# A change to a kernel

A Trainium2 kernel in raw Bass. Each change is traced through the code before it is run; then its result is given, and at the end why.

## The inputs

From the reference program:

~~~python
D_MODEL = 1024
BATCH = 1
SEQ = 512
DEPTH = 2
N_A_LAYERS = DEPTH // 2
N_B_LAYERS = DEPTH - N_A_LAYERS
GDN_HEADS = 8
GDN_DK = 128
GDN_DV = 128
GDN_QK_WIDTH = GDN_HEADS * GDN_DK
GDN_V_WIDTH = GDN_HEADS * GDN_DV
GDN_CONV = 4
GDN_CHUNK = 64
GDN_IN_WIDTH = 2 * GDN_QK_WIDTH + 2 * GDN_V_WIDTH + 2 * GDN_HEADS
FOX_HEADS = 16
FOX_HD = 64
FOX_WIDTH = FOX_HEADS * FOX_HD
FOX_QBLOCK = 128
KV_WIDTH = 2 * FOX_WIDTH + FOX_HEADS
D_FF = int(math.ceil(8 * D_MODEL / 3 / 256) * 256)
RMS_EPS = 1e-6
DEPTH_2 = 1
CHUNK = 64
ROPE_THETA = 10000.0
NEG_INF = -1e30
A_HEADS = 8
A_HEAD_DIM = 64
A_WIDTH = A_HEADS * A_HEAD_DIM
IDX_HEADS = 8
IDX_DIM = 64
IDX_ROPE_DIM = 32
TOPK_MAX = 256
SPARSE_Q_BLOCK = 32
B_HEADS = 8
B_NOPE_DIM = 64
B_ROPE_DIM = 32
B_QK_DIM = B_NOPE_DIM + B_ROPE_DIM
B_V_DIM = 64
B_WIDTH = B_HEADS * B_V_DIM
Q_LORA = 384
KV_LORA = 256
DENSE_Q_BLOCK = 128
D_MIX = A_WIDTH + B_WIDTH
_drawn_inputs = setup_inputs
def setup_inputs(seed=0):
    out = dict(first_inputs(seed))
    for name, value in second_inputs(seed + 1).items():
        if name != "x":
            out[name + "_2"] = value
    return out
def setup_inputs(seed=0):
    import zlib
    import numpy as np
    out = dict(_drawn_inputs(seed))
    spreads = {}
    factors = {'norm_gain_2': 8.0,
     'a_q_norm_2': 8.0,
     'a_k_norm_2': 8.0,
     'b_q_latent_norm_2': 8.0,
     'b_kv_latent_norm_2': 8.0,
     'w_uq_2': 2.952,
     'b_q_norm_2': 8.0,
     'b_k_norm_2': 8.0}
    for name, (base, spread) in spreads.items():
        noise = np.random.default_rng([zlib.crc32(name.encode()), seed]).standard_normal(out[name].shape)
        drawn = base * np.exp(spread * noise) if base else spread * noise
        out[name] = __import__('jax').numpy.asarray(drawn.astype(out[name].dtype))
    for name, factor in factors.items():
        out[name] = (out[name] * factor).astype(out[name].dtype)
    return out
~~~

## The kernel

This version passes the check below. Parts that the changes do not touch are left out, as marked.

~~~python
import math
from contextlib import ExitStack
import numpy as np
import concourse.bass as bass
from concourse import mybir
F32 = mybir.dt.float32
F32R = mybir.dt.float32r
ALU = mybir.AluOpType
ACT = mybir.ActivationFunctionType
AX_X = mybir.AxisListType.X
P = 128
D = 1024
SEQ = 512
TT = SEQ // P
KT = D // P
SLOT = 2048
GH, GD = 8, 128
FH, FD = 16, 64
# ... lines 19 to 23 left out
BQ = BN + BR
# ... lines 25 to 27 left out
MAX_NEG = -3.4028234663852886e38
# ... lines 29 to 32 left out
BASE = {}
NSLOT = 0
for _name, _count in STAGES:
    BASE[_name] = NSLOT
# ... lines 37 to 49 left out
KB = 1024
# ... lines 51 to 53 left out
AT_HHI, AT_HLO = 80 * KB, 96 * KB
AT_GAIN = 112 * KB
AT_XN = 120 * KB
AT_JUNK = 128 * KB
AT_ARENA = 132 * KB
def program(nc, x_in, wpack, wba, wf, gains, convw, vecs, consts, masks, out):
    ctx = ExitStack()
    with ctx:
        base = (nc.sbuf_base + 63) // 64 * 64
        def at(name, offset, shape, dt=F32):
            return nc.alloc_sbuf_tensor_at(name, shape, dt, offset=base + offset)
        sems = {}
        def sem(name):
            if name not in sems:
                sems[name] = ctx.enter_context(nc.semaphore(name))
            return sems[name]
# ... lines 70 to 76 left out
        hT_hi = at("hT_hi", AT_HHI, [P, KT, SEQ], F32R)
        hT_lo = at("hT_lo", AT_HLO, [P, KT, SEQ], F32R)
# ... lines 79 to 82 left out
        PS = ctx.enter_context(nc.psum_tensor("PS", [P, 8, 512], F32))
        def const(name):
            a, n = CAT[name]
            return csb[:, a:a + n]
        ident = const("ident")
        ones = const("upto")[:, 128:256]
        small_at = [0]
        def stat(n):
            a = small_at[0]
            small_at[0] += n
            assert small_at[0] <= 2 * KB
            return small[:, a:a + n]
# ... lines 95 to 111 left out
        def low_ready(eng, n, i=0):
            eng.wait_ge(w_lo, 4 * n + 4 + 8 * i)
# ... lines 114 to 125 left out
        class Norm:
            def __init__(self, turn, nth, nth_stat, g, x_ready, same=None, bank=lambda t: 2 * t):
                self.x0, self.s0, self.p0 = TT * nth, TT * nth_stat, 2 * TT * turn
                self.g, self.x_ready, self.same = g, x_ready, same
                self.ss, self.rt, self.r = (stat(TT) for _ in range(3)) if same is None else (None, None, same.r)
                self.T = Turn(turn, lambda t, k: xn[t % 2][:, k * P:(k + 1) * P],
                              lambda eng, t: eng.wait_ge(sem("norm_xn"), self.x0 + t + 1), bank)
# ... lines 133 to 135 left out
            def act_rt(self, t):
                nc.scalar.wait_ge(sem("norm_ss"), self.s0 + t + 1)
                nc.scalar.activation(self.rt[:, t:t + 1], self.ss[:, t:t + 1], ACT.Sqrt, scale=1.0 / D,
                                     bias=epsb[:, :]).then_inc(sem("norm_rt"), 1)
# ... lines 140 to 167 left out
            def dve(self):
                for t in range(0, TT, 2):
                    self.dve_xn(t)
                    self.dve_xn(t + 1)
                    self.T.dve(t)
                    self.T.dve(t + 1)
# ... lines 174 to 189 left out
        class Turn:
            def __init__(self, nth, src, ready, bank=lambda t: 2 * t, order=(0, 1, 2, 3)):
                self.n0, self.src, self.ready, self.bank, self.order = 2 * TT * nth, src, ready, bank, order
            def pe_tile(self, t, before=None):
                self.ready(nc.tensor, t)
                if before:
                    before(nc.tensor, t)
                for half in range(2):
                    for k in range(4):
                        last = nc.tensor.transpose(PS[:, self.bank(t) + half, k * P:(k + 1) * P],
                                                   self.src(t, 4 * half + k), ident)
                    last.then_inc(sem("turn_ps"), 1)
            def pe(self):
                for t in self.order:
                    self.pe_tile(t)
            def act_tile(self, t):
                for half in range(2):
                    nc.scalar.wait_ge(sem("turn_ps"), self.n0 + 2 * self.order.index(t) + half + 1)
                    nc.scalar.activation(hT_hi[:, 4 * half:4 * half + 4, t * P:(t + 1) * P],
                                         PS[:, self.bank(t) + half, :].rearrange("p (k c) -> p k c", k=4),
                                         ACT.Copy).then_inc(sem("turn_hi"), 1)
            def act(self):
                for t in self.order:
                    self.act_tile(t)
            def dve(self, t):
                for half in range(2):
                    nc.vector.wait_ge(sem("turn_hi"), self.n0 + 2 * self.order.index(t) + half + 1)
                    o = (slice(None), slice(4 * half, 4 * half + 4), slice(t * P, (t + 1) * P))
                    nc.vector.tensor_tensor(hT_lo[o], PS[:, self.bank(t) + half, :].rearrange("p (k c) -> p k c", k=4),
                                            hT_hi[o].bitcast(F32), ALU.subtract).then_inc(sem("turn_lo"), 1)
            def tile_done(self, eng, t):
                eng.wait_ge(sem("turn_lo"), self.n0 + 2 * self.order.index(t) + 2)
# ... lines 222 to 229 left out
        class Mix:
            def __init__(self, nth, stage, nslots, g, x_in=None):
                self.x_in = x_in
                self.n0, self.m0 = TT * nth, (TT - 1) * nth
                self.b, self.ns, self.g = BASE[stage], nslots, g
                self.ss, self.rt, self.r = (stat(TT) for _ in range(3))
# ... lines 236 to 240 left out
            def pe_slot(self, n, first, final, lhi, llo, ready=None, tiles=range(TT), piece=False, halves=False, used=None):
# ... lines 242 to 276 left out
            def pe_last(self, slot, turn=None):
                for m, t in ((0, 0), (0, 1), (1, 0), (1, 1), (0, 2), (1, 2), (0, 3)):
                    slot(m, [t])
                if turn:
                    turn.pe_tile(0)
                    turn.pe_tile(1)
                slot(1, [3])
# ... lines 284 to 286 left out
            def act_rt(self, t):
                nc.scalar.wait_ge(sem("mix_ss"), self.n0 + t + 1)
                nc.scalar.activation(self.rt[:, t:t + 1], self.ss[:, t:t + 1], ACT.Sqrt, scale=1.0 / D,
                                     bias=epsb[:, :]).then_inc(sem("mix_rt"), 1)
            def dve_x(self, t):
                v = nc.vector
                v.wait_ge(sem("mix_rt"), self.n0 + t + 1)
                v.reciprocal(self.r[:, t:t + 1], self.rt[:, t:t + 1]).then_inc(dve_step, 1)
# ... lines 295 to 305 left out
                v.tensor_tensor(xt, xt, y, ALU.add).then_inc(sem("mix_x"), 1)
                v.wait_ge(sem("mix_x"), self.n0 + t + 1)
            def x_ready(self, eng, t):
                eng.wait_ge(sem("mix_x"), self.n0 + t + 1)
        CHAIN = ["M0", "M1", "N0", "N1", "M2", "T0", "T1", "N2", "S", "M3", "N3", "T2", "T3"]
        def act_chain(mix, norm, split):
            nc.scalar.activation(warm[:, mix.n0 // TT:mix.n0 // TT + 1], epsb[:, :], ACT.Sqrt).then_inc(sem("warm"), 1)
# ... lines 313 to 328 left out
        N0 = Norm(0, 0, 0, 0, x_loaded)
        GOUT = Mix(0, "gout", 4, 1, lambda eng, t: eng.wait_ge(sem(f"x_in{t}"), 32))
        NF0 = Norm(2, 1, 1, 2, GOUT.x_ready)
        FOUT0 = Mix(1, "fout0", FT // 2, 3)
# ... lines 333 to 341 stand in the diff
                    between()
                for k in range(KT):
                    w = (slice(None), slice(k * 256 + h * P, k * 256 + (h + 1) * P))
# ... lines 345 to 347 left out
                    nc.tensor.matmul(o, whi[q][w], hT_hi[:, k, :], start=(k == 0), stop=False)
                    nc.tensor.matmul(o, whi[q][w], hT_lo[:, k, :], start=False, stop=False)
                    last = nc.tensor.matmul(o, wlo[q][w], hT_hi[:, k, :], start=False, stop=(k == KT - 1))
# ... lines 351 to 412 left out
        def bt(ap, shape):
            return ap.unsqueeze(len(ap.shape)).to_broadcast(shape)
# ... lines 415 to 654 left out
        def quad(b):
            return slice(32 * b, 32 * b + 32)
# ... lines 657 to 691 left out
        def act_pairs(x):
            nc.scalar.wait_ge(sem("l32_p"), x + 1)
            nc.scalar.activation(Pl[:, 16 * x:16 * x + 16, :], PS[:, 6 + x, :].rearrange("p (n j) -> p n j", n=16), ACT.Copy,
                                 scale=-1.0).then_inc(sem("l32_e"), 1)
# ... lines 696 to 721 left out
        def act_corner(c):
            nc.scalar.wait_ge(sem("l64_p"), c + 1)
            nc.scalar.activation(W[HI, GH * c:GH * c + GH, :], PS[HI, 6 + c % 2, :].rearrange("p (n j) -> p n j", n=GH), ACT.Copy,
                                 scale=-1.0).then_inc(sem("l64_e"), 1)
# ... lines 726 to 800 left out
        def pe_scores(c):
            t = nc.tensor
            for hf in range(2):
                if c < TT - 1:
                    gw(t, "kd", c, hf)
                else:
                    gw(t, "o", c - 1, hf)
                if c == 0:
                    t.wait_ge(sem("silu"), NQKV)
                group("QK", 6, hf, lambda h: kT[:, h, ct(c)], lambda h: qT[:, h, ct(c)])
# ... lines 811 to 1206 left out
        class Ffn:
            def __init__(self, l, norm, mix, after):
                self.norm, self.mix, self.next = norm, mix, after
                self.b, self.c = BASE[f"fin{l}"], BASE[f"fout{l}"]
                self.p0, self.h0 = FT * l, NP * l
# ... lines 1212 to 1303 left out
        class Attention:
            def __init__(self, q, k, v, mask, out, by_vector, gate=None, ready=None, parts=False):
                self.q, self.k, self.v, self.mask, self.out = q, k, v, mask, out
                self.by_vector, self.gate, self.ready = by_vector, gate, ready
                self.parts = parts
        class Attend:
            def __init__(self, before, groups, banks, pbuf, ptbuf):
# ... lines 1311 to 1331 left out
            def pe_scores(self, n):
                t = nc.tensor
                g, att, i, h = self.unit(n)
                if n >= 4:
                    t.wait_ge(sem("at_exp"), self.u0 + n - 3)
                t.matmul(PS[:, self.banks[0][n % 4], 0:(i + 1) * P].rearrange("p (j c) -> p j c", c=P), att.q(h, i),
                         att.k(h, 0, i + 1), start=True, stop=True).then_inc(sem("at_score"), 1)
# ... lines 1339 to 1349 left out
            def pe_turn(self, n):
                t = nc.tensor
                g, att, i, h = self.unit(n)
                t.wait_ge(sem("at_exp"), self.u0 + n + 1)
                if n >= 2:
                    self.copied(n - 2)
                for j in range(i + 1):
                    last = t.transpose(PS[:, self.banks[1][n % 2], j * P:(j + 1) * P], self.pbuf[n % 4][:, j * P:(j + 1) * P], ident)
                last.then_inc(sem("at_turned"), 1)
            def pe_values(self, n):
                t = nc.tensor
                g, att, i, h = self.unit(n)
                self.copied(n)
                if h % 8 == 0 and g >= 2:
                    t.wait_ge(sem("at_out"), self.g0 + g - 1)
                c = (h % 8) * 64
                for j in range(i + 1):
                    last = t.matmul(PS[:, self.banks[2][g % 2], c:c + 64], self.ptbuf[n % 4][:, j * P:(j + 1) * P], att.v(h, j),
                                    start=(j == 0), stop=(j == i))
                last.then_inc(sem("at_pv"), 1)
# ... lines 1370 to 1384 left out
            def exp(self, n):
                a = nc.scalar
                g, att, i, h = self.unit(n)
                a.wait_ge(sem("at_max"), self.u0 + n + 1)
                if n >= 4:
                    a.wait_ge(sem("at_turned"), self.u0 + n - 3)
                w, c = (i + 1) * P, 8 * g + h % 8
                a.activation(self.pbuf[n % 4][:, 0:w], PS[:, self.banks[0][n % 4], 0:w], ACT.Exp, bias=self.nm[:, n % 4:n % 4 + 1],
                             scale=-1.0, accum_out=self.rs[:, c:c + 1]).then_inc(sem("at_exp"), 1)
            def copy_ready(self, eng, n):
                eng.wait_ge(sem("at_turned"), self.u0 + n + 1)
                if n >= 4:
                    eng.wait_ge(sem("at_pv"), self.u0 + n - 3)
            def copy_views(self, n):
                w = (self.unit(n)[2] + 1) * P
                return self.ptbuf[n % 4][:, 0:w], PS[:, self.banks[1][n % 2], 0:w]
            def act(self, begun, hooks={}):
                a = nc.scalar
                for m in range(self.macros + 1):
# ... lines 1404 to 1406 left out
                    for n in (2 * m - 2, 2 * m - 1):
                        if n >= 0 and not self.on_v[n]:
                            self.copy_ready(a, n)
                            o, i = self.copy_views(n)
                            a.activation(o, i, ACT.Copy).then_inc(sem("at_pt_a"), 1)
                    if m in hooks:
                        hooks[m]()
            def dve_max(self, n):
                v = nc.vector
                g, att, i, h = self.unit(n)
                v.wait_ge(sem("at_score"), self.u0 + n + 1)
                if att.ready and h % 8 == 0 and i:
                    att.ready(i)
                s = PS[:, self.banks[0][n % 4], 0:(i + 1) * P]
                v.tensor_tensor_reduce(out=s, in0=s, in1=att.mask(i), scale=-1.0, scalar=-MAX_NEG, op0=ALU.add, op1=ALU.min,
                                       accum_out=self.nm[:, n % 4:n % 4 + 1]).then_inc(sem("at_max"), 1)
            def dve_out(self, g):
# ... lines 1424 to 1427 left out
                v.reciprocal(self.ri[:, c], self.rs[:, c]).then_inc(dve_step, 1)
# ... lines 1429 to 1435 left out
                v.tensor_tensor(att.out(g, i, b), o, att.gate(i) if att.gate else r, ALU.mult).then_inc(sem("at_out"), 1)
            def dve(self, begun, hooks={}):
                v = nc.vector
                for m in range(self.macros + 2):
                    for n in (2 * m, 2 * m + 1):
                        if begun <= n < len(self.units):
                            self.dve_max(n)
                    for n in (2 * m - 2, 2 * m - 1):
                        if 0 <= n < len(self.units) and self.on_v[n]:
                            self.copy_ready(v, n)
                            o, i = self.copy_views(n)
                            v.tensor_copy(o, i).then_inc(sem("at_pt_v"), 1)
                    if m in hooks:
                        hooks[m]()
# ... lines 1450 to 1461 stand in the diff
            v.memset(masks[n][:, 0:SEQ - P], 0.0).then_inc(dve_step, 1)
            v.tensor_copy(masks[n][:, SEQ - P:SEQ], const(diagonal)).then_inc(dve_step, 1)
            stepped(2)
# ... lines 1465 to 1508 stand in the diff
            pe_heads("fk")
# ... lines 1510 to 1517 stand in the diff
            tok_slot(b + 3, 4, 4, 512, 0, False, True, tiles=[0], piece=True, turned=2)
            turn_logits(6, 2)
            tok_slot(b + 3, 4, 4, 512, 0, False, True, tiles=[1], done="fv_half", turned=2)
            NQ.T.pe_tile(0)
            t.wait_ge(sem("fna"), 1)
            NQ.T.pe_tile(1)
            tok_slot(b + 3, 4, 4, 512, 0, False, True, tiles=[2, 3], turned=2)
            n = BASE["fq"]
            NQ.T.tile_done(t, 1)
# ... lines 1527 to 1529 left out
            for j in range(TT):
                last = t.matmul(PS[0:16, 5, j * P:SEQ], lf[:, j, :], const("upto")[:, 0:SEQ - j * P], start=(j == 0),
                                stop=(j == TT - 1), skip_group_check=True)
# ... lines 1533 to 1539 stand in the diff
            NQ.T.tile_done(t, 3)
            for m in range(2):
                feat_tile(n + m, 2)
# ... lines 1543 to 1549 stand in the diff
            a.activation(FV[:, :, 0:512], PS[:, 4:8, :], ACT.Copy).then_inc(sem("fv"), 1)
            act_split(b + 3)
            act_split(b + 4)
            a.wait_ge(sem("f_logits"), 1)
            a.activation(logitT[:, :], PS[0:16, 4, :], ACT.Copy).then_inc(sem("logitT"), 1)
            a.wait_ge(sem("fv_half"), 1)
            a.activation(FV[:, 0:2, 512:1024], PS[:, 2:4, :], ACT.Copy).then_inc(sem("fv"), 1)
# ... lines 1557 to 1559 left out
            a.activation(fe[:, :, :], fna[:, :, :], ACT.Exp).then_inc(gate_a, 1)
            a.wait_ge(gate_a, 6)
            a.activation(fln[:, :, :], fe[:, :, :], ACT.Ln, bias=1.0).then_inc(gate_a, 1)
            a.activation(warm[:, 5:6], epsb[:, :], ACT.Exp).then_inc(sem("warm"), 1)
            a.wait_ge(w_used, b + 4)
# ... lines 1565 to 1583 stand in the diff
            v.wait_ge(sem("logits"), 2)
            v.tensor_tensor(fl[:, :, :], PS[:, 6, 0:64].rearrange("p (t h) -> p t h", t=TT), rows(bfg, TT),
                            ALU.add).then_inc(dve_step, 1)
            stepped()
            v.tensor_scalar(fm[:, :, :], fl[:, :, :], 0.0, None, ALU.min).then_inc(dve_step, 1)
            stepped()
            v.scalar_tensor_tensor(out=fna[:, :, :], in0=fm[:, :, :], scalar=2.0, in1=fl[:, :, :], op0=ALU.mult,
                                   op1=ALU.subtract).then_inc(sem("fna"), 1)
            for t in (0, 1):
                NQ.T.dve(t)
            for t in (2, 3):
# ... lines 1595 to 1627 stand in the diff
            act_split(BASE[stage] + 4)
            act_chain(mix, norm, BASE[stage] + 5)
        SLOTS_2 = [n for n, _ in SECOND]
        DENSE = ["cq", "qi", "uq0", "uq1", "qa", "ckv", "ka", "ukv0", "ukv1", "ga", "gb", "va"]
# ... lines 1632 to 1639 left out
        gz = at("gz", AT_ARENA + 32 * KB, [P, TT, D])
# ... lines 1641 to 1650 left out
        score = [at(f"score{i}", AT_GAIN + 12 * KB + 2 * KB * i, [P, SEQ]) for i in range(3)]
        topm = [at(f"topm{i}", AT_GAIN + 2 * KB * i, [P, SEQ]) for i in range(3)]
        pbuf = [at(f"pbuf{i}", AT_HLO + 2 * KB * i, [P, SEQ]) for i in range(4)]
        ptbuf = [at(f"ptbuf{i}", AT_ARENA + 16 * KB + 2 * KB * i, [P, SEQ]) for i in range(4)]
# ... lines 1655 to 1665 left out
        def evac_done(eng, name, pair):
            eng.wait_ge(sem("evac"), 2 * DENSE.index(name) + pair + 1)
        def turned_out(eng, name):
            eng.wait_ge(sem("turned_out"), TURNS.index(name) + 1)
        def dense(name, after=None):
            t, after = nc.tensor, after or {}
# ... lines 1672 to 1703 left out
        def act_evac(name, pair):
            a = nc.scalar
            if pair == 0:
                a.wait_ge(sem("pair"), DENSE.index(name) + 1)
# ... lines 1708 to 1712 left out
            if name in ("ga", "gb"):
                c = 512 * (name == "gb")
                a.activation(gz[:, ts, c:c + 512], PS[:, ts, :], ACT.Silu).then_inc(sem("evac"), 1)
            elif name in ("cq", "ckv"):
                o = {"cq": cqb, "ckv": ckvb}[name]
                a.activation(o[:, ts, :], PS[:, ts, 0:COLS[name]], ACT.Copy).then_inc(sem("evac"), 1)
            elif name in ("uq0", "uq1"):
                h = hs(int(name[2]))
                a.activation(qb[:, ts, h, 0:BQ], PS[:, ts, 0:384].rearrange("p t (h c) -> p t h c", h=4),
                             ACT.Copy).then_inc(sem("evac"), 1)
            elif name in ("ukv0", "ukv1"):
                h, i = hs(int(name[3])), PS[:, ts, :].rearrange("p t (h c) -> p t h c", h=4)
                a.activation(vb[:, ts, h, :], i[:, :, :, BN:P], ACT.Copy).then_inc(sem("vb"), 1)
                a.activation(kb[:, ts, h, 0:BN], i[:, :, :, 0:BN], ACT.Copy).then_inc(sem("evac"), 1)
            else:
                o = {"qi": qi, "qa": qa, "ka": ka, "va": va}[name].rearrange("p t h c -> p t (h c)")
                a.activation(o[:, ts, :], PS[:, ts, :], ACT.Copy).then_inc(sem("evac"), 1)
        def act_lat_squares(name, pair):
# ... lines 1731 to 1733 left out
            if name == "ckv":
                a.wait_ge(sem("sums"), 2)
                a.wait_ge(sem("root"), 2)
            for t in (2 * pair, 2 * pair + 1):
# ... lines 1738 to 1740 left out
                a.activation(sqs[:, 0:c1 - c0], x[:, t, c0:c1], ACT.Square, accum_out=rms_s[:, t:t + 1]).then_inc(sem("lat_ss"), 1)
        def act_squares(name):
            a = nc.scalar
            evac_done(a, {"qb0": "uq0", "qb1": "uq1", "kb": "ukv1"}.get(name, name), 1)
            if name != "qb0":
                a.wait_ge(sem("sums"), SUMS.index(name))
# ... lines 1747 to 1760 left out
                a.wait_ge(sem("sums"), {"qb": 2, "qa": 3, "ka": 4, "kb": 5}[name])
# ... lines 1762 to 1766 left out
            a.wait_ge(sem("turned"), TURNS.index(name) + 1)
# ... lines 1768 to 1814 left out
            last.then_inc(sem("turned"), 1)
# ... lines 1816 to 1826 left out
        def dve_rope(x, half, tables, signal=None):
# ... lines 1828 to 1831 left out
            c1, s1, c2, s2 = (tab.unsqueeze(2).to_broadcast(shape) for tab in tables)
# ... lines 1833 to 1877 left out
        def dve_rope_key():
# ... lines 1879 to 1884 left out
            v.tensor_reduce(ssr, sq, AX_X, ALU.add).then_inc(dve_step, 1)
            stepped()
            dve_rope(krb[:, :, :].unsqueeze(2), 16, TABLES["kb"])
        def dve_sums(name):
# ... lines 1889 to 1894 left out
            if name == "kb":
                v.tensor_reduce(o, square_view(name), AX_X, ALU.add).then_inc(dve_step, 1)
                stepped()
                v.tensor_tensor(o, o, bt(ssr, [P, TT, BH]), ALU.add).then_inc(sem("sums"), 1)
            else:
                v.tensor_reduce(o, square_view(name), AX_X, ALU.add).then_inc(sem("sums"), 1)
# ... lines 1901 to 1935 left out
        def dve_index(us):
            v = nc.vector
            for u in us:
# ... lines 1939 to 1944 left out
                else:
                    v.wait_ge(sem("idx_sum"), u)
                    v.scalar_tensor_tensor(out=s, in0=PS[:, 4 + u % 4, 0:n], scalar=w, in1=s, op0=ALU.mult,
                                           op1=ALU.add).then_inc(sem("idx_sum"), 1)
                if h == AH - 1:
# ... lines 1950 to 1952 left out
                    v.memset(score[i - 1][0:64, n - 64:n], NEG).then_inc(dve_step, 1)
                    stepped()
        ROUNDS = TOPK // 8
        def top_find(r):
            i = 2 - r // ROUNDS
            nc.vector.max(top8[:, :], score[i][:, 0:(i + 2) * P]).then_inc(dve_step, 1)
        def top_mark(r):
# ... lines 1960 to 1962 left out
            v.match_replace(s, top8[:, :], s, MAX_NEG).then_inc(dve_step, 1)
            stepped()
            if r % ROUNDS == ROUNDS - 1:
                v.tensor_scalar(topm[i][:, 0:(i + 2) * P], s, MAX_NEG, NEG, ALU.not_equal, ALU.mult).then_inc(sem("mask"), 1)
        def mask_a(i):
            return topm[i - 1][:, 0:(i + 1) * P] if i else mask_row(1, 0)
        def gate(side):
            return lambda i: gz[:, i, 512 * side:512 * side + 512].rearrange("p (a b c) -> p a b c", a=4, b=2)
        qaT, kaT = (x.rearrange("p t h c -> p t (h c)") for x in (qa, ka))
        def half_of(h):
            return slice(64 * (h % 2), 64 * (h % 2) + 64), slice((h // 2) * P, (h // 2 + 1) * P)
        MLA = Attention(lambda h, i: qb[0:BQ, i, h, :], lambda h, a, b: kb[0:BQ, a:b, h, :],
                        lambda h, j: vb[:, j, h, :], lambda i: mask_row(1, i), lambda g, i, b: gate(1)(i), lambda i: False,
                        gate=gate(1))
        SPA = Attention(lambda h, i: qaT[half_of(h)[0], i, half_of(h)[1]],
                        lambda h, a, b: kaT[half_of(h)[0], a:b, half_of(h)[1]],
# ... lines 1979 to 1986 stand in the diff
            turned_out(nc.tensor, "Tkb1")
            for n in range(4):
                LAST.pe_scores(n)
        def pe_second():
            n = SLOT_OF["cq"]
            N2.T.tile_done(nc.tensor, 1)
            def unit(m, c):
                if m == 0 and c > 1:
                    N2.T.tile_done(nc.tensor, c)
# ... lines 1996 to 2021 left out
        def pe_out():
            t = nc.tensor
            def ready(tt):
                T2.tile_done(t, tt)
                if tt == 1:
                    t.wait_ge(sem("at_out"), LAST.g0 + len(LAST.groups))
            def slot(m, tiles, halves=False):
                n = BASE["out2"] + m
                if m < 3 or tiles[0]:
                    low_ready(t, n)
                OUT.pe_slot(n, m == 0, m == 3, lambda kk, tt: hT_hi[:, 2 * m + kk, tt * P:(tt + 1) * P],
                            lambda kk, tt: hT_lo[:, 2 * m + kk, tt * P:(tt + 1) * P], ready if m == 0 else None, tiles,
                            m == 3 and tiles[0] == 0, halves)
# ... lines 2035 to 2043 left out
        def act_second():
# ... lines 2045 to 2111 left out
            nc.scalar.activation(warm[:, 6:7], epsb[:, :], ACT.Exp).then_inc(sem("warm"), 1)
# ... lines 2113 to 2123 left out
        def dve_second():
# ... lines 2125 to 2154 left out
            hooks = {m: lambda: top(1) for m in range(1, 16, 2)}
# ... lines 2156 to 2159 left out
            for t in range(TT - 1):
                OUT.mix_ready(v, t)
                x2 = x_sb[:, ROWS[t], :].rearrange("p (a b) -> p a b", a=2)
                v.tensor_tensor(x2, x2, PS[:, 2 * t:2 * t + 2, :], ALU.add).then_inc(sem("out_x"), 1)
            for half in range(2):
# ... lines 2165 to 2169 left out
                v.tensor_tensor(x2, x2, PS[:, 2 * TT - 2 + half, :], ALU.add).then_inc(sem("out_x"), 1)
# ... lines 2171 to 2184 left out
        def _(t):
            t.wait_ge(sem("ident_in"), 16)
            N0.pe_first(BASE["qkv"])
            t.wait_ge(sem("const_in"), 16)
            pe_gdn()
# ... lines 2190 to 2196 stand in the diff
        def _(a):
            a.wait_ge(sem("eps"), 1)
            N0.act_first()
            act_gdn()
# ... lines 2201 to 2208 stand in the diff
        @block.vector
        def _(v):
            v.memset(epsb[:, :], EPS).then_inc(sem("eps"), 1)
            v.memset(colv[:, 5:7], 1.0).then_inc(sem("cols"), 1)
            N0.dve()
            dve_gdn()
# ... lines 2215 to 2223 stand in the diff
        def pool_low(n0, n1):
            p = nc.gpsimd
            def low(n, q, width=SLOT, third=False):
                hi, lo = (third_hi, third_lo) if third else (whi[q], wlo[q])
                p.wait_ge(w_hi, n + 1)
                cut = [width * k // 8 * 2 for k in range(5)]
                for a, b in zip(cut, cut[1:]):
                    p.tensor_tensor(lo[:, a:b], wraw[q][:, a:b], hi[:, a:b].bitcast(F32),
                                    ALU.subtract).then_inc(w_lo, 1)
# ... lines 2233 to 2249 left out
        def _(p):
            pool_low(0, 2)
            p.wait_ge(sem("ws_hi"), 1)
            p.tensor_tensor(wslo[:, :], wsraw[:, :], wshi[:, :].bitcast(F32), ALU.subtract).then_inc(sem("ws_lo"), 1)
            p.memset(W[quad(0), :, 32:64], 0.0).then_inc(sem("W0"), 1)
# ... lines 2255 to 2263 left out
            pool_low(ZB + 3, ZB + 4)
            pool_z(0, 2)
            pool_z(0, 3)
            pool_low(ZB + 4, ZB + 5)
            for t in range(3):
                pool_z(1, t)
            pool_low(ZB + 5, ZB + 6)
# ... lines 2271 to 2277 stand in the diff
        @block.sync
        def _(s):
            def load(n0, n1):
                def one(n, q, i=0):
# ... lines 2282 to 2321 left out
            gain_load(2, lambda e: e.wait_ge(sem("g_og"), TT))
            load(BASE["gout"] + 4, BASE["fout0"])
            gain_load(3, lambda e: GOUT.x_ready(e, TT - 1))
            load(BASE["fout0"], BASE["fk"] + 2)
# ... lines 2326 to 2335 stand in the diff
            load(BASE["fo"] + 4, BASE["fout1"])
            gain_load(8, lambda e: FO.x_ready(e, TT - 1))
            gain_load(9, lambda e: NF1.T.done(e))
# ... lines 2339 to 2373 left out
def pack(inputs):
    n = {k: np.asarray(v) for k, v in inputs.items()}
    slots = []
    def add(a):
# ... lines 2378 to 2381 left out
    def tiles(w, k0, nk, c0, c1):
# ... lines 2383 to 2436 left out
~~~

## The check

Each version is built for the chip and then run in the instruction-level simulator with its race detector on. The run must end, and the outputs must be finite and agree with the reference within bounds. A version can fail by a data race, a semaphore race, a deadlock, NaN or inf, wrong values, a read of memory that it has not written, or a refusal by the build. The simulator fills memory that was never written with NaN and refuses most reads of bytes that still belong to an earlier tile.

## Change 1, to the kernel above

~~~diff
--- before.py
+++ after.py
@@ -333,9 +333,9 @@
         NKV = Norm(3, 2, 2, 4, FOUT0.x_ready)
         NQ = Norm(4, 3, 0, 5, FOUT0.x_ready, NKV, lambda t: 4 + 2 * (t % 2))
         FO = Mix(2, "fo", 4, 6)
-        NF1 = Norm(6, 4, 3, 7, FO.x_ready)
+        NF1 = Norm(5, 4, 3, 7, FO.x_ready)
         FOUT1 = Mix(3, "fout1", FT // 2, 8)
-        N2 = Norm(7, 5, 4, 9, FOUT1.x_ready)
+        N2 = Norm(6, 5, 4, 9, FOUT1.x_ready)
         def feat_slot(q, n=None, between=None):
             for h in range(2):
                 if h and between:
@@ -1450,12 +1450,17 @@
                     for n in (2 * m - 4, 2 * m - 3):
                         if n in self.last:
                             self.dve_out(self.last.index(n))
-        KA = at("KA", AT_ARENA, [P, FH, SEQ])
-        QA = at("QA", AT_ARENA + 32 * KB, [P, FH, SEQ])
+        FP = FH // 2
+        K2 = at("K2", AT_ARENA, [P, FP, SEQ])
+        Q2 = at("Q2", AT_ARENA + 16 * KB, [P, FP, SEQ])
+        fp = [at(f"fp{i}", AT_ARENA + 32 * KB + 4 * KB * i, [P, 2, SEQ]) for i in range(2)]
+        fo_t = [at(f"fo_t{i}", AT_ARENA + 40 * KB + 2 * KB * i, [P, SEQ]) for i in range(2)]
+        c2 = at("c2", AT_ARENA + 44 * KB, [P, SEQ], F32R)
+        sel = at("sel", AT_ARENA + 46 * KB, [P, FH], F32R)
+        frs = at("frs", AT_ARENA + 48 * KB, [P, TT, 2, FD])
+        fri = at("fri", AT_ARENA + 50 * KB, [P, SEQ])
         FV = at("FV", AT_ARENA + 64 * KB, [P, TT, D])
-        crow = [at(f"crow{i}", AT_ARENA + 80 * KB + 2 * KB * i, [16, SEQ]) for i in range(2)]
-        fp = [at(f"fp{i}", AT_ARENA + 80 * KB + 2 * KB * i, [P, SEQ]) for i in (0, 1, 2, 4)]
-        fpt = [at(f"fpt{i}", AT_XN + 2 * KB * i, [P, SEQ]) for i in range(4)]
+        fpt = [at(f"fpt{i}", AT_XN + 4 * KB * i, [P, 2, SEQ]) for i in range(2)]
         masks = [at("causal", AT_ARENA + 86 * KB, [P, SEQ]), at("chunks", AT_JUNK + 2 * KB, [P, SEQ])]
         def dve_mask(n, diagonal):
             v = nc.vector
@@ -1465,44 +1470,182 @@
         def mask_row(n, i):
             return masks[n][:, (TT - 1 - i) * P:SEQ]
         fl, fm, fna, fe, fln, lf = (stat(TT * FH).rearrange("p (t h) -> p t h", t=TT) for _ in range(6))
-        FOX = Attention(lambda h, i: QA[0:66, h, i * P:(i + 1) * P],
-                        lambda h, a, b: KA[0:66, h, a * P:b * P].rearrange("p (j c) -> p j c", c=P),
-                        lambda h, j: FV[:, j, h * FD:(h + 1) * FD], lambda i: mask_row(0, i),
-                        lambda g, i, b: QA[:, 4 * b:4 * b + 4, i * P:(i + 1) * P].rearrange("p a (b c) -> p a b c", b=2),
-                        lambda i: i >= 2)
-        FIRST = Attend([], [(FOX, i, b) for pair in ((2, 1), (3, 0)) for b in range(2) for i in pair],
-                       ((2, 3, 6, 7), (4, 5), (0, 1)), fp, fpt)
-        FT_ = Turn(5, lambda t, k: QA[:, k, t * P:(t + 1) * P],
-                   lambda eng, t: eng.wait_ge(sem("at_out"), {2: 3, 1: 4, 3: 7, 0: 8}[t]),
-                   lambda t: {2: 2, 1: 6, 3: 6, 0: 0}[t], (2, 1, 3, 0))
+        class Pairs:
+            ORDER = (0, 3, 1, 2)
+            def __init__(self, banks, turned, outs):
+                self.macros = [(p, i) for p in range(FP) for i in self.ORDER]
+                self.banks, self.turned, self.outs = banks, turned, outs
+                self.nm, self.rs = stat(4), stat(2 * len(self.macros))
+                self.n = len(self.macros)
+            def score(self, m, r):
+                return PS[:, self.banks[m % 2][r], 0:(self.macros[m][1] + 1) * P]
+            def pe_scores(self, m):
+                t = nc.tensor
+                p, i = self.macros[m]
+                if m >= 2:
+                    t.wait_ge(sem("fx_exp"), 2 * (m - 2) + 2)
+                for r in range(2):
+                    x = slice(64 * r, 64 * r + 64)
+                    t.matmul(self.score(m, r), Q2[x, p, i * P:(i + 1) * P], K2[x, p, 0:(i + 1) * P], start=True, stop=False)
+                for r in range(2):
+                    x = slice(64 * r, 64 * r + 64)
+                    t.matmul(self.score(m, r), sel[x, 2 * p + r:2 * p + r + 1].to_broadcast([64, P]), c2[x, 0:(i + 1) * P],
+                             start=False, stop=True).then_inc(sem("fx_score"), 1)
+            def pe_turn(self, m):
+                t = nc.tensor
+                i = self.macros[m][1]
+                if m >= 1:
+                    t.wait_ge(sem("fx_pt"), m)
+                for r in range(2):
+                    t.wait_ge(sem("fx_exp"), 2 * m + r + 1)
+                    for j in range(i + 1):
+                        last = t.transpose(PS[:, self.turned[r], j * P:(j + 1) * P], fp[m % 2][:, r, j * P:(j + 1) * P], ident)
+                last.then_inc(sem("fx_turned"), 1)
+            def pe_values(self, m):
+                t = nc.tensor
+                p, i = self.macros[m]
+                t.wait_ge(sem("fx_pt"), m + 1)
+                if m % 4 == 0 and p >= 1:
+                    t.wait_ge(sem("fx_inv"), p)
+                for j in range(i + 1):
+                    for r in range(2):
+                        last = t.matmul(PS[64 * r:64 * r + 64, self.outs[p % 2], i * P:(i + 1) * P], FV[:, j, (2 * p + r) * FD:(2 * p + r + 1) * FD],
+                                        fpt[m % 2][:, r, j * P:(j + 1) * P], start=(j == 0), stop=(j == i))
+                last.then_inc(sem("fx_pv"), 1)
+            def pe_sums(self, p):
+                t = nc.tensor
+                t.wait_ge(sem("fx_rows"), p + 1)
+                if p:
+                    t.wait_ge(sem("fx_final"), p)
+                for i in range(TT):
+                    last = t.transpose(PS[:, self.outs[(p + 1) % 2], i * P:(i + 1) * P], frs[:, i, :, :].rearrange("p r d -> p (r d)"), ident)
+                last.then_inc(sem("fx_sums"), 1)
+            def pe(self, begun, hooks):
+                for m in range(self.n + 2):
+                    if begun <= m < self.n:
+                        self.pe_scores(m)
+                    if m in hooks:
+                        hooks[m]()
+                    if m % 4 == 1 and m > 4:
+                        self.pe_sums(m // 4 - 1)
+                    if 0 <= m - 1 < self.n:
+                        self.pe_turn(m - 1)
+                    if 0 <= m - 2 < self.n:
+                        self.pe_values(m - 2)
+            def exp(self, m):
+                a = nc.scalar
+                w = (self.macros[m][1] + 1) * P
+                for r in range(2):
+                    n = 2 * m + r
+                    a.wait_ge(sem("fx_max"), n + 1)
+                    if m >= 2:
+                        a.wait_ge(sem("fx_turned"), m - 1)
+                    c = 8 * self.macros[m][0] + 2 * self.macros[m][1] + r
+                    a.activation(fp[m % 2][:, r, 0:w], self.score(m, r), ACT.Exp, bias=self.nm[:, n % 4:n % 4 + 1], scale=-1.0,
+                                 accum_out=self.rs[:, c:c + 1]).then_inc(sem("fx_exp"), 1)
+            def copy_ready(self, eng, m):
+                eng.wait_ge(sem("fx_turned"), m + 1)
+                if m >= 2:
+                    eng.wait_ge(sem("fx_pv"), m - 1)
+            def copy_views(self, m):
+                w = (self.macros[m][1] + 1) * P
+                return fpt[m % 2][:, :, 0:w], PS[:, self.turned[0]:self.turned[0] + 2, 0:w]
+            def by_vector(self, m):
+                return self.macros[m][1] in (1, 2)
+            def act_high(self, p):
+                a = nc.scalar
+                a.wait_ge(sem("fx_final"), p + 1)
+                a.activation(hT_hi[:, p, :], fo_t[p % 2][:, :], ACT.Copy).then_inc(sem("fx_hi"), 1)
+            def act(self, begun):
+                a = nc.scalar
+                for m in range(self.n + 1):
+                    if begun <= m < self.n:
+                        self.exp(m)
+                    if m >= 1 and not self.by_vector(m - 1):
+                        self.copy_ready(a, m - 1)
+                        o, i = self.copy_views(m - 1)
+                        a.activation(o, i, ACT.Copy).then_inc(sem("fx_pt"), 1)
+                    if m >= 7 and m % 4 == 3:
+                        self.act_high(m // 4 - 1)
+                self.act_high(FP - 1)
+            def dve_max(self, m):
+                v = nc.vector
+                for r in range(2):
+                    n = 2 * m + r
+                    v.wait_ge(sem("fx_score"), n + 1)
+                    v.tensor_tensor_reduce(out=self.score(m, r), in0=self.score(m, r), in1=mask_row(0, self.macros[m][1]),
+                                           scale=-1.0, scalar=-MAX_NEG, op0=ALU.add, op1=ALU.min,
+                                           accum_out=self.nm[:, n % 4:n % 4 + 1]).then_inc(sem("fx_max"), 1)
+            def dve_inverse(self, p):
+                v = nc.vector
+                v.wait_ge(sem("fx_sums"), p + 1)
+                v.reciprocal(fri[:, :], PS[:, self.outs[(p + 1) % 2], :]).then_inc(sem("fx_inv"), 1)
+            def dve_final(self, p):
+                v = nc.vector
+                v.wait_ge(sem("fx_inv"), p + 1)
+                v.wait_ge(sem("fx_pv"), 4 * p + 4)
+                if p >= 2:
+                    v.wait_ge(sem("fx_lo"), p - 1)
+                v.tensor_tensor(fo_t[p % 2][:, :], PS[:, self.outs[p % 2], :], fri[:, :], ALU.mult).then_inc(sem("fx_final"), 1)
+            def dve(self, begun):
+                v = nc.vector
+                for m in range(self.n + 1):
+                    if begun <= m < self.n:
+                        self.dve_max(m)
+                    if m >= 1 and self.by_vector(m - 1):
+                        self.copy_ready(v, m - 1)
+                        o, i = self.copy_views(m - 1)
+                        v.tensor_copy(o, i).then_inc(sem("fx_pt"), 1)
+                    if m % 4 == 1 and m > 4:
+                        self.dve_inverse(m // 4 - 1)
+                    if m % 4 == 2 and m > 4:
+                        self.dve_final(m // 4 - 1)
+                self.dve_inverse(FP - 1)
+                self.dve_final(FP - 1)
+            def pool(self):
+                for p in range(FP):
+                    self.pool_rows(p)
+                    if p:
+                        self.pool_low(p - 1)
+                self.pool_low(FP - 1)
+            def pool_rows(self, p):
+                e = nc.gpsimd
+                e.wait_ge(sem("fx_exp"), 8 * p + 8)
+                if p:
+                    e.wait_ge(sem("fx_sums"), p)
+                e.tensor_copy(frs.rearrange("p i r d -> p (i r) d"), bt(self.rs[:, 8 * p:8 * p + 8], [P, 8, FD])).then_inc(sem("fx_rows"), 1)
+            def pool_low(self, p):
+                e = nc.gpsimd
+                e.wait_ge(sem("fx_hi"), p + 1)
+                e.tensor_tensor(hT_lo[:, p, :], fo_t[p % 2][:, :], hT_hi[:, p, :].bitcast(F32), ALU.subtract).then_inc(sem("fx_lo"), 1)
+        FIRST = Pairs(((2, 3), (6, 7)), (4, 5), (0, 1))
         def pe_heads(stage, start=None):
             b = BASE[stage]
-            h0 = 8 if stage == "fq" else 0
+            h0 = 4 if stage == "fq" else 0
             for m in range(2, 4):
-                nc.tensor.wait_ge(sem("heads_a"), h0 + 2 * (m - 1))
-                nc.tensor.wait_ge(sem("heads_v"), h0 + 2 * (m - 1))
+                nc.tensor.wait_ge(sem("heads_a"), h0 + m - 1)
+                nc.tensor.wait_ge(sem("heads_v"), h0 + m - 1)
                 feat_slot((b + m) % 2, b + m, start if m == 3 else None)
         def act_heads(stage, dst, scale, ms=range(4)):
             b = BASE[stage]
             for m in ms:
                 nc.scalar.wait_ge(w_used, b + m + 1)
-                for r in range(2):
-                    nc.scalar.activation(dst[0:64, 4 * m + r, :], PS[64 * r:64 * r + 64, 2 * ((b + m) % 2), :], ACT.Copy,
-                                         scale=scale).then_inc(sem("heads_a"), 1)
+                nc.scalar.activation(dst[:, 2 * m, :], PS[:, 2 * ((b + m) % 2), :], ACT.Copy,
+                                     scale=scale).then_inc(sem("heads_a"), 1)
                 act_split(b + m + 2)
         def dve_heads(stage, dst, scale, ms=range(4)):
             b = BASE[stage]
             for m in ms:
                 nc.vector.wait_ge(w_used, b + m + 1)
-                for r in range(2):
-                    nc.vector.tensor_scalar(dst[0:64, 4 * m + 2 + r, :], PS[64 * r:64 * r + 64, 2 * ((b + m) % 2) + 1, :],
-                                            scale, None, ALU.mult).then_inc(sem("heads_v"), 1)
+                nc.vector.tensor_scalar(dst[:, 2 * m + 1, :], PS[:, 2 * ((b + m) % 2) + 1, :],
+                                        scale, None, ALU.mult).then_inc(sem("heads_v"), 1)
         def pe_fox_scores():
-            nc.tensor.wait_ge(sem("heads_a"), 14)
-            nc.tensor.wait_ge(sem("heads_v"), 14)
-            nc.tensor.wait_ge(sem("crows_in"), 32)
-            for n in range(4):
-                FIRST.pe_scores(n)
+            nc.tensor.wait_ge(sem("heads_a"), 7)
+            nc.tensor.wait_ge(sem("heads_v"), 7)
+            nc.tensor.wait_ge(sem("sel"), 4)
+            nc.tensor.wait_ge(sem("c_both"), 1)
+            for m in range(2):
+                FIRST.pe_scores(m)
         def pe_foxproj():
             t = nc.tensor
             NKV.pe_head(BASE["fk"])
@@ -1510,8 +1653,8 @@
             b = BASE["fv"]
             for m in range(2):
                 tok_slot(b + m, 4 * m, 4, 512, 4, m == 0, m == 1, piece=True)
-            t.wait_ge(sem("heads_a"), 8)
-            t.wait_ge(sem("heads_v"), 8)
+            t.wait_ge(sem("heads_a"), 4)
+            t.wait_ge(sem("heads_v"), 4)
             tok_slot(b + 2, 0, 4, 512, 0, True, False, piece=True, turned=2)
             t.wait_ge(sem("fv"), 1)
             small_product(1, 4, "f_logits")
@@ -1533,7 +1676,7 @@
             last.then_inc(sem("c_sum"), 1)
             t.wait_ge(sem("fv"), 3)
             feat_tile(n + 1, 0, halves=(0,), piece=True)
-            t.wait_ge(sem("c_rows"), 2)
+            t.wait_ge(sem("c_low"), 1)
             NQ.T.pe_tile(2)
             NQ.T.pe_tile(3)
             feat_tile(n + 1, 0, halves=(1,))
@@ -1543,7 +1686,7 @@
             pe_heads("fq", pe_fox_scores)
         def act_foxproj():
             a = nc.scalar
-            act_heads("fk", KA, 1.0)
+            act_heads("fk", K2, 1.0)
             b = BASE["fv"]
             act_split(b + 2)
             a.wait_ge(w_used, b + 2)
@@ -1565,19 +1708,22 @@
             a.activation(FV[:, 2:4, 512:1024], PS[:, 0:2, :], ACT.Copy).then_inc(sem("fv"), 1)
             act_split(b + 5)
             a.wait_ge(sem("c_sum"), 1)
-            a.activation(crow[0][:, :], PS[0:16, 5, :], ACT.Copy).then_inc(sem("c_rows"), 1)
-            a.activation(crow[1][:, :], PS[0:16, 5, :], ACT.Copy, scale=-1.0).then_inc(sem("c_rows"), 1)
+            a.wait_ge(sem("c_zero"), 1)
+            a.activation(c2[0:FH, :], PS[0:FH, 5, :], ACT.Copy, scale=-1.0).then_inc(sem("c_high"), 1)
+            a.wait_ge(sem("c_low"), 1)
+            a.activation(c2[64:64 + 48, :], c2[0:48, :].bitcast(F32), ACT.Copy).then_inc(sem("c_both"), 1)
             NQ.T.act_tile(2)
             NQ.T.act_tile(3)
-            act_heads("fq", QA, FD ** -0.5, range(3))
-            for n in range(4):
-                FIRST.exp(n)
-            act_heads("fq", QA, FD ** -0.5, range(3, 4))
+            act_heads("fq", Q2, FD ** -0.5, range(3))
+            for m in range(2):
+                FIRST.exp(m)
+            act_heads("fq", Q2, FD ** -0.5, range(3, 4))
         def dve_foxproj():
             v = nc.vector
-            dve_heads("fk", KA, 1.0)
-            v.memset(KA[64:66, :, :], 1.0).then_inc(sem("rows1"), 1)
-            v.memset(QA[64:66, :, :], 1.0).then_inc(sem("rows1"), 1)
+            dve_heads("fk", K2, 1.0)
+            v.memset(c2[:, :].bitcast(F32), 0.0).then_inc(sem("c_zero"), 1)
+            for k in range(4):
+                v.tensor_copy(sel[quad(k), :], const("ident")[quad(k), 32 * k:32 * k + FH]).then_inc(sem("sel"), 1)
             dve_mask(0, "negcausal")
             NQ.dve_xn(0)
             NQ.dve_xn(1)
@@ -1595,33 +1741,38 @@
                 NQ.dve_xn(t)
             v.wait_ge(gate_a, 7)
             v.tensor_tensor(lf[:, :, :], fm[:, :, :], fln[:, :, :], ALU.subtract).then_inc(sem("lf"), 1)
+            v.wait_ge(sem("c_high"), 1)
+            v.scalar_tensor_tensor(out=c2[32:32 + FH, :], in0=PS[0:FH, 5, :], scalar=-1.0, in1=c2[0:FH, :].bitcast(F32),
+                                   op0=ALU.mult, op1=ALU.subtract).then_inc(sem("c_low"), 1)
             for t in (2, 3):
                 NQ.T.dve(t)
-            dve_heads("fq", QA, FD ** -0.5, range(3))
-            for n in range(4):
-                FIRST.dve_max(n)
-            dve_heads("fq", QA, FD ** -0.5, range(3, 4))
+            dve_heads("fq", Q2, FD ** -0.5, range(3))
+            for m in range(2):
+                FIRST.dve_max(m)
+            dve_heads("fq", Q2, FD ** -0.5, range(3, 4))
         def pe_fox():
+            t = nc.tensor
             def last_heads():
-                nc.tensor.wait_ge(sem("heads_a"), 16)
-                nc.tensor.wait_ge(sem("heads_v"), 16)
-            FIRST.pe(4, {2: last_heads, 32: lambda: FT_.pe_tile(2), 33: lambda: FT_.pe_tile(1)})
-        def pe_rows(mix, stage, turn, after=None):
+                t.wait_ge(sem("heads_a"), 8)
+                t.wait_ge(sem("heads_v"), 8)
             def slot(m, tiles, used=None):
                 if m < 3 or tiles[0]:
-                    low_ready(nc.tensor, BASE[stage] + m)
-                mix.pe_slot(BASE[stage] + m, m == 0, m == 3, lambda kk, tt: hT_hi[:, 2 * m + kk, tt * P:(tt + 1) * P],
-                            lambda kk, tt: hT_lo[:, 2 * m + kk, tt * P:(tt + 1) * P],
-                            (lambda tt: turn.tile_done(nc.tensor, tt)) if m == 0 else None, tiles,
-                            m == 3 and tiles[0] == 0, used=used)
+                    low_ready(t, BASE["fo"] + m)
+                FO.pe_slot(BASE["fo"] + m, m == 0, m == 3, lambda kk, tt: hT_hi[:, 2 * m + kk, tt * P:(tt + 1) * P],
+                           lambda kk, tt: hT_lo[:, 2 * m + kk, tt * P:(tt + 1) * P],
+                           lambda tt: t.wait_ge(sem("fx_lo"), 2 * m + 2), tiles, m == 3 and tiles[0] == 0, used=used)
+            def first_tile(tt, n):
+                t.wait_ge(sem("fx_exp"), n)
+                slot(0, [tt], False)
+            n = FIRST.n
+            FIRST.pe(2, {2: last_heads, n: lambda: first_tile(1, 2 * n - 2), n + 1: lambda: first_tile(3, 2 * n)})
+            slot(1, [1], False)
+            t.wait_ge(sem("fx_pt"), n)
             slot(0, [2], False)
-            turn.tile_done(nc.tensor, 1)
-            turn.pe_tile(3)
-            slot(0, [1], False)
-            turn.pe_tile(0)
-            slot(0, [3, 0], True)
-            slot(1, range(TT))
-            mix.pe_last(lambda m, tiles: slot(2 + m, tiles), after)
+            t.wait_ge(sem("fx_final"), FP)
+            slot(0, [0], True)
+            slot(1, [3, 2, 0], True)
+            FO.pe_last(lambda m, tiles: slot(2 + m, tiles), NF1.T)
         def act_rows(mix, stage, norm):
             for m in range(2):
                 act_split(BASE[stage] + m + 2)
@@ -1979,8 +2130,8 @@
                         lambda h, j: va[:, j, h, :], mask_a, lambda g, i, b: gate(0)(i), lambda i: i < 2, gate=gate(0),
                         ready=lambda i: nc.vector.wait_ge(sem("mask"), 4 - i), parts=True)
         ROWS = (3, 0, 2, 1)
-        LAST = Attend([FIRST], [(x, i, 0) for x in (MLA, SPA) for i in ROWS], ((4, 5, 6, 7), (0, 1), (2, 3)), pbuf, ptbuf)
-        T2 = Turn(8, lambda t, k: gz[:, ROWS[t], k * P:(k + 1) * P], lambda eng, t: eng.wait_ge(sem("at_out"), LAST.g0 + TT + t + 1),
+        LAST = Attend([], [(x, i, 0) for x in (MLA, SPA) for i in ROWS], ((4, 5, 6, 7), (0, 1), (2, 3)), pbuf, ptbuf)
+        T2 = Turn(7, lambda t, k: gz[:, ROWS[t], k * P:(k + 1) * P], lambda eng, t: eng.wait_ge(sem("at_out"), LAST.g0 + TT + t + 1),
                   lambda t: 4 + 2 * (t % 2))
         OUT = Mix(4, "out2", 4, None)
         def pe_scores_early():
@@ -2190,7 +2341,6 @@
             F0.pe()
             pe_foxproj()
             pe_fox()
-            pe_rows(FO, "fo", FT_, NF1.T)
             F1.pe()
             pe_second()
         @block.scalar
@@ -2201,8 +2351,7 @@
             act_rows(GOUT, "gout", NF0)
             F0.act()
             act_foxproj()
-            FIRST.act(4)
-            FT_.act()
+            FIRST.act(2)
             act_rows(FO, "fo", NF1)
             F1.act()
             act_second()
@@ -2215,9 +2364,7 @@
             dve_chain(GOUT, NF0)
             F0.dve()
             dve_foxproj()
-            FIRST.dve(4, {32: lambda: FT_.dve(2), 33: lambda: FT_.dve(1)})
-            for t in (3, 0):
-                FT_.dve(t)
+            FIRST.dve(2)
             dve_chain(FO, NF1)
             F1.dve()
             dve_second()
@@ -2271,7 +2418,9 @@
             pool_z(1, 3)
             pool_low(BASE["gout"] + 2, BASE["fin0"])
             pool_low(BASE["fin0"], BASE["fk"])
-            pool_low(BASE["fk"], BASE["fin1"])
+            pool_low(BASE["fk"], BASE["fo"] + 2)
+            FIRST.pool()
+            pool_low(BASE["fo"] + 2, BASE["fin1"])
             pool_low(BASE["fin1"], BASE["in2"])
             pool_low(BASE["in2"], BASE["in2b"])
             pool_low(BASE["in2b"], NSLOT)
@@ -2326,10 +2475,6 @@
             gain_load(4, lambda e: NF0.T.done(e))
             gain_load(5, lambda e: FOUT0.x_ready(e, TT - 1))
             load(BASE["fk"] + 2, BASE["fo"])
-            s.wait_ge(sem("c_rows"), 2)
-            s.wait_ge(sem("rows1"), 2)
-            s.dma_start(KA[64:65, :, :], crow[1][:, :]).then_inc(sem("crows_in"), 16)
-            s.dma_start(QA[65:66, :, :], crow[0][:, :]).then_inc(sem("crows_in"), 16)
             load(BASE["fo"], BASE["fo"] + 4)
             gain_load(6, lambda e: NKV.T.done(e))
             gain_load(7, lambda e: NQ.T.done(e))
~~~

### Trace

1. Hunks in order.
   - `NF1` and `N2` get turn numbers 5 and 6.
   - KA, QA and crow give way to K2, Q2 (arena 0–32K), `fp` 32–40K, `fo_t` 40–44K, c2 44K, sel 46K, frs 48K, fri 50K, and `fpt` at AT_XN.
   - `FOX`, the first `Attend` and `FT_` give way to `Pairs`, with banks 2,3/6,7 for scores, 4,5 for turns, 0,1 for outputs, and `fx_*` semaphores.
   - The heads counts are halved.
   - c_rows becomes c_high/c_low/c_both, with c_zero and sel.
   - `pe_fox` takes in the `fo` projection.
   - `LAST` and `T2` are renumbered. The Pool gains `FIRST.pool()`. Two DMAs go.

2. Numbering. NQ is turn 4, so `n0` is 32 and its counts end at 40. NF1 as turn 5 starts at 40, N2 as 6 at 48, T2 as 7 at 56. `FT_` held 5, so nothing is skipped. `at_*` is now used by `LAST` alone, whose `[]` leaves no earlier units.

3. Heads. Each m gives one increment on heads_a and one on heads_v: 4 for fk, 8 after fq. `pe_heads` waits `h0 + m - 1`: 5 and 6 for fq. `pe_fox_scores` waits 7, so three fq copies are done. p = 0 needs only `Q2[:, 0, :]`, from m = 0. Banks 2,3 already took the early scores at this spot, with the fourth fq slot in the other pair; `last_heads` (8) precedes `pe_values(0)` into bank 0.

4. Is the forget bias complete? DVE memsets all of c2 (c_zero). ACT waits c_sum and c_zero, then writes rows 0:16 (c_high). DVE waits c_high, then writes rows 32:48 (c_low). ACT waits c_low and copies 0:48 to 64:112 (c_both). PE waits c_both and four sel increments. sel covers all four quadrants with ones at 32k+h, so each 64-row half sums high and low of -c_j. The dropped c_i is constant along a row and cancels in softmax. Every byte read has been written.

5. Does that exchange lock up? DVE emits lf before waiting for c_high; PE needs lf for c_sum, and waits c_low only before `NQ.T.pe_tile(2)`, which reuses banks 4,5. ACT has c_high before `NQ.T.act_tile(2)`. DVE has c_low before `NQ.T.dve(2)`. No cycle. The removed DMAs and their crows_in wait leave no reader behind.

6. c_low has one PSUM input and one SBUF input, within the Trainium skill's limit of one PSUM tensor input per VectorE instruction. The Pool touches only rs, frs, fo_t and hT, all SBUF. The F32R operand with step 0 from `sel[...].to_broadcast([64, P])` and the F32 zero fill through `bitcast(F32)` have no rule against them in the skill; builder treatment stays a residual doubt.

7. Score matmuls: r = 0 uses rows 0:64 and bank 2 (or 6), r = 1 uses rows 64:128 and bank 3 (or 7). The skill's PSUM page forbids different row tiles in one bank; here each has its own. The bias matmul has start=False into the same bank as its own start.

8. `fx_pt` is raised by both ACT (i = 0, 3) and DVE (i = 1, 2). Can increments swap? Copy m waits fx_turned m+1; `pe_turn(m)` waits fx_pt m, meaning copies 0..m-1 are done. So copy m cannot begin before copy m-1 completes, and each count names one copy. This closes the semaphore suspicion.

9. Buffer reuse, middle trip m = 6. `pe_scores(6)` waits fx_exp 10, so exp(4) has left banks 2,3, and nm slots 0,1 are free as well. exp(6) waits fx_turned 5, so `pe_turn(4)` has read fp[0]. Copy 6 waits fx_pv 5, so values(4) has read fpt[0]. Each distance is right.

10. Values: r = 0 goes to partitions 0:64, r = 1 to 64:128 of one bank, both groups open across j. By the skill, the zero region is bank × written quadrants, so these starts do not clear each other. Different i groups run one after another in other columns, and cleared bits leave data in place.

11. The sums share an output bank: could they destroy values? `pe_sums(0)` at m = 5 writes bank 1; values(4), the first of p = 1, run at m = 6 after fx_inv 1. `pe_sums(1)` at m = 9 writes bank 0 after fx_final 1. Last: `pe_sums(7)` at m = 33 writes bank 0 after fx_final 7, while values(31) finish in bank 1. DVE `inverse(7)` and `final(7)` follow the loop. Reuse of fri is ordered too: inverse(p) waits for sums(p), which waits for fx_final p.

12. Broadcast layout: rs column 8p+2i+r is copied to frs (i, r, d), and its transpose gives row 64r+d, column query of block i, the same layout as values. Pool waits fx_exp 8p+8 and, for reuse, fx_sums p.

13. Deadlock around the Pool: rows(1) needs exp(7), then low(0) needs fx_hi 1, which ACT gives at m = 7 after exp(7). final(2), DVE m = 14, waits fx_lo 1, long available. rows(2) needs exp(11), which precedes m = 14. At the end, rows(7) needs exp(31), low(6) needs fx_hi 7 from ACT m = 31, and low(7) needs ACT's final act_high. No circle.

14. Pool order: `pool_low` through fo+1 comes before `FIRST.pool()`; those splits come from act_heads fq at m = 2 and 3 (b+4, b+5). fo+2 and fo+3 come after. PE needs them only for slots 2 and 3, by which time the Pool can have finished.

15. Output projection. Tile 1 (banks 2,3) waits fx_exp 62, so exp(30) is done; tile 3 (6,7) waits 64; tile 2 (4,5) waits fx_pt 32; tile 0 (0,1) waits fx_final 8. These bank numbers follow the 2t layout; the body of `pe_slot` is left out. slot(0,[1]) waits fx_lo 2, slot 1 fx_lo 4. Used marks: slot 0 on its last tile 0, then slot 1 on [3,2,0], in slot order.

16. hT_hi is overwritten at pair p after fx_final, which follows fx_pv, so the fq matmuls that read the old contents lie earlier in PE's in-order stream. fo_t reuse: final(p) waits fx_lo p-1, the low of p-2.

17. Weighing. No printed line shows a race, cycle, unwritten read or wrong index. The riskiest new access is the sums transpose into the other output bank, closed by `t.wait_ge(sem("fx_final"), p)` and `t.wait_ge(sem("fx_inv"), p)`. What remains is builder treatment of the step-0 F32R operand and the left-out `pe_slot`. The forecast is a pass.

Verdict before the run: it passes the check (chance of passing: 79 in 100).

### Result

The version passed the check. It also gave the right result on a Trainium2 chip.

## Why change 1 passed

A near version was refused by the build:

~~~text
AssertionError: matmul: the stationary operand (lhsT) lowers to [[2048, 128], [1, 2], [0, 64]], which must be a [K, M] pattern with exactly one free dimension (got 3 dims including the partition dim); slice or rearrange lhsT so its free dims merge (the compiler back end: "RHS AP can only have one free dimension")
  line 2335, in _: pe_fox()
  line 1760, in pe_fox: FIRST.pe(2, {2: last_heads, n: lambda: first_tile(1, 2 * n - 2), n + 1: lambda: first_tile(3, 2 * n)})
  line 1534, in pe: self.pe_sums((m - 3) // 2)
  line 1522, in pe_sums: last = t.transpose(PS[:, self.sums, c:c + P],
~~~

From that version to this one (the hunks that bear on the fault; 6 others are left out):

~~~diff
--- before.py
+++ after.py
@@ -1458,4 +1458,6 @@
         c2 = at("c2", AT_ARENA + 44 * KB, [P, SEQ], F32R)
         sel = at("sel", AT_ARENA + 46 * KB, [P, FH], F32R)
+        frs = at("frs", AT_ARENA + 48 * KB, [P, TT, 2, FD])
+        fri = at("fri", AT_ARENA + 50 * KB, [P, SEQ])
         FV = at("FV", AT_ARENA + 64 * KB, [P, TT, D])
         fpt = [at(f"fpt{i}", AT_XN + 4 * KB * i, [P, 2, SEQ]) for i in range(2)]
@@ -1503,23 +1505,19 @@
                 t = nc.tensor
                 p, i = self.macros[m]
-                g = m // 2
                 t.wait_ge(sem("fx_pt"), m + 1)
-                if m % 2 == 0 and g >= 2:
-                    t.wait_ge(sem("fx_final"), g - 1)
-                c = 256 * (g % 2) + P * (m % 2)
+                if m % 4 == 0 and p >= 1:
+                    t.wait_ge(sem("fx_inv"), p)
                 for j in range(i + 1):
                     for r in range(2):
-                        last = t.matmul(PS[64 * r:64 * r + 64, self.outs, c:c + P], FV[:, j, (2 * p + r) * FD:(2 * p + r + 1) * FD],
+                        last = t.matmul(PS[64 * r:64 * r + 64, self.outs[p % 2], i * P:(i + 1) * P], FV[:, j, (2 * p + r) * FD:(2 * p + r + 1) * FD],
                                         fpt[m % 2][:, r, j * P:(j + 1) * P], start=(j == 0), stop=(j == i))
                 last.then_inc(sem("fx_pv"), 1)
-            def pe_sums(self, g):
+            def pe_sums(self, p):
                 t = nc.tensor
-                t.wait_ge(sem("fx_ri"), g + 1)
-                if g >= 2:
-                    t.wait_ge(sem("fx_final"), g - 1)
-                for k in range(2):
-                    c = 256 * (g % 2) + P * k
-                    last = t.transpose(PS[:, self.sums, c:c + P],
-                                       self.ri[:, 4 * g + 2 * k:4 * g + 2 * k + 2].unsqueeze(2).to_broadcast([P, 2, FD]), ident)
+                t.wait_ge(sem("fx_rows"), p + 1)
+                if p:
+                    t.wait_ge(sem("fx_final"), p)
+                for i in range(TT):
+                    last = t.transpose(PS[:, self.outs[(p + 1) % 2], i * P:(i + 1) * P], frs[:, i, :, :].rearrange("p r d -> p (r d)"), ident)
                 last.then_inc(sem("fx_sums"), 1)
             def pe(self, begun, hooks):
@@ -1578,19 +1577,15 @@
                                            scale=-1.0, scalar=-MAX_NEG, op0=ALU.add, op1=ALU.min,
                                            accum_out=self.nm[:, n % 4:n % 4 + 1]).then_inc(sem("fx_max"), 1)
-            def dve_inverse(self, g):
+            def dve_inverse(self, p):
                 v = nc.vector
-                v.wait_ge(sem("fx_exp"), 4 * g + 4)
-                v.reciprocal(self.ri[:, 4 * g:4 * g + 4], self.rs[:, 4 * g:4 * g + 4]).then_inc(sem("fx_ri"), 1)
-            def dve_final(self, g):
-                v, p = nc.vector, g // 2
-                v.wait_ge(sem("fx_sums"), g + 1)
-                v.wait_ge(sem("fx_pv"), 2 * g + 2)
+                v.wait_ge(sem("fx_sums"), p + 1)
+                v.reciprocal(fri[:, :], PS[:, self.outs[(p + 1) % 2], :]).then_inc(sem("fx_inv"), 1)
+            def dve_final(self, p):
+                v = nc.vector
+                v.wait_ge(sem("fx_inv"), p + 1)
+                v.wait_ge(sem("fx_pv"), 4 * p + 4)
                 if p >= 2:
                     v.wait_ge(sem("fx_lo"), p - 1)
-                o = fo_t[p % 2].rearrange("p (i q) -> p i q", i=TT)
-                o = o[:, 1:3, :] if g % 2 else o[:, 0:4:3, :]
-                c = slice(256 * (g % 2), 256 * (g % 2) + 256)
-                x, y = (PS[:, b, c].rearrange("p (k q) -> p k q", k=2) for b in (self.outs, self.sums))
-                v.tensor_tensor(o, x, y, ALU.mult).then_inc(sem("fx_final"), 1)
+                v.tensor_tensor(fo_t[p % 2][:, :], PS[:, self.outs[p % 2], :], fri[:, :], ALU.mult).then_inc(sem("fx_final"), 1)
             def dve(self, begun):
                 v = nc.vector
@@ -1602,14 +1597,27 @@
                         o, i = self.copy_views(m - 1)
                         v.tensor_copy(o, i).then_inc(sem("fx_pt"), 1)
-                    if m and m % 2 == 0:
-                        self.dve_inverse(m // 2 - 1)
-                    if m >= 4 and m % 2 == 0:
-                        self.dve_final(m // 2 - 2)
-                self.dve_final(self.groups - 1)
+                    if m % 4 == 1 and m > 4:
+                        self.dve_inverse(m // 4 - 1)
+                    if m % 4 == 2 and m > 4:
+                        self.dve_final(m // 4 - 1)
+                self.dve_inverse(FP - 1)
+                self.dve_final(FP - 1)
+            def pool(self):
+                for p in range(FP):
+                    self.pool_rows(p)
+                    if p:
+                        self.pool_low(p - 1)
+                self.pool_low(FP - 1)
+            def pool_rows(self, p):
+                e = nc.gpsimd
+                e.wait_ge(sem("fx_exp"), 8 * p + 8)
+                if p:
+                    e.wait_ge(sem("fx_sums"), p)
+                e.tensor_copy(frs.rearrange("p i r d -> p (i r) d"), bt(self.rs[:, 8 * p:8 * p + 8], [P, 8, FD])).then_inc(sem("fx_rows"), 1)
             def pool_low(self, p):
                 e = nc.gpsimd
                 e.wait_ge(sem("fx_hi"), p + 1)
                 e.tensor_tensor(hT_lo[:, p, :], fo_t[p % 2][:, :], hT_hi[:, p, :].bitcast(F32), ALU.subtract).then_inc(sem("fx_lo"), 1)
-        FIRST = Pairs(((2, 3), (6, 7)), (4, 5), 0, 1)
+        FIRST = Pairs(((2, 3), (6, 7)), (4, 5), (0, 1))
         def pe_heads(stage, start=None):
             b = BASE[stage]
~~~

The place that could most easily have broken is the operand of the sums transpose. The rule comes from the message: the stationary operand must be a [K, M] pattern with exactly one free dimension. The near version passed `self.ri[...].unsqueeze(2).to_broadcast([P, 2, FD])`, which lowers to `[[2048, 128], [1, 2], [0, 64]]`. Steps 1 and 0 cannot merge, so the build refused it in `pe_sums`.

Here Pool first writes the repeats out, `e.tensor_copy(frs.rearrange("p i r d -> p (i r) d"), bt(...))`. PE then transposes `frs[:, i, :, :].rearrange("p r d -> p (r d)")`: r steps 64 and d steps 1, so they merge into 128 contiguous elements. `sel[...].to_broadcast([64, P])` is legal by the same rule, having one free dimension of step 0.

The copy adds waits: fx_exp 8p+8, fx_sums p before `frs` is rewritten, fx_rows p+1 before PE reads.

The near `dve_final` also multiplied two PSUM views, banks `self.outs` and `self.sums`. The PSUM page says VectorE then reads the second as zeros (not run). Now `fri` in SBUF is the second input.

The trace in hindsight. The forecast was right. Steps 11 to 13 decided it: they recount correctly, for example `pe_sums(7)` at m = 33 into bank 0 after fx_final 7 while values(31) use bank 1, and final(2) at m = 14 waiting fx_lo 1. Step 12 describes the `frs` layout but does not test its free dimensions, and step 6 lists operand rules without that one. So step 17 names the bank hand-over as the riskiest access, while the near version broke on the shape of that same transpose's operand. The pass settles the step-0 F32R doubt of steps 6 and 17 and the left-out `pe_slot` body behind step 15. Step 3's bank pair for the fourth fq slot rests on unprinted BASE values.

To carry over. When a per-partition statistic is broadcast into a matmul or transpose, write out the stationary operand's steps and check that its free dimensions merge into one. If they are materialised first, check the copy's waits, and that the later vector multiply has only one PSUM input.
